# A change to a kernel

A Trainium2 kernel in Tile. Each change is traced through the code before it is run; then its result is given, and at the end why.

## The inputs

From the reference program:

~~~python
D_MODEL = 1024
BATCH = 1
SEQ = 512
DEPTH = 1
D_MIX = D_MODEL
D_POOL = D_MIX // 2
D_CONV = D_MIX - D_POOL
POOL_WINDOWS = (2, 4, 8, 16)
N_POOL_GROUPS = len(POOL_WINDOWS)
POOL_GROUP_DIM = D_POOL // N_POOL_GROUPS
N_CONV_HEADS = 8
CONV_WIDTH = 3
D_IN_PROJ = D_POOL + 3 * D_CONV
N_EXPERTS = 32
TOP_K = 4
D_FF = D_MODEL
SWIGLU_LIMIT = 7.0
SWIGLU_ALPHA = 1.702
EXPERT_BLOCK = 128
PLE_DIM = 256
DEEPNORM_ALPHA = (2.0 * DEPTH) ** 0.25
DEEPNORM_BETA = (8.0 * DEPTH) ** -0.25
LN_EPS = 1e-5
kernel_name = "hybrid_pool_shortconv_moe_deepnorm"
_first_inputs = setup_inputs
_narrow_inputs = setup_inputs
~~~

The reference program's inputs, by name, type and shape:

~~~text
x: float32 [1, 512, 1024]
p: float32 [1, 1, 512, 256]
w_in: float32 [1, 1024, 2048]
pool_mix: float32 [1, 4, 128, 128]
pool_scale: float32 [1, 512]
conv_w: float32 [1, 3, 512]
w_out: float32 [1, 1024, 1024]
ln1_g: float32 [1, 1024]
ln1_b: float32 [1, 1024]
router_w: float32 [1, 1024, 32]
router_b: float32 [1, 32]
w_gate_up: float32 [1, 32, 1024, 2048]
b_gate_up: float32 [1, 32, 2048]
w_down: float32 [1, 32, 1024, 1024]
b_down: float32 [1, 32, 1024]
ln2_g: float32 [1, 1024]
ln2_b: float32 [1, 1024]
ple_proj: float32 [1, 256, 1024]
ple_gate_w: float32 [1, 1024, 1024]
ple_gate_b: float32 [1, 1024]
ln3_g: float32 [1, 1024]
ln3_b: float32 [1, 1024]
~~~

## The kernel

This version passes the check below.

~~~python
import math
from collections import deque
from contextlib import ExitStack
from functools import partial
import concourse.bass as bass
import concourse.tile as tile
from concourse import mybir
from concourse._compat import with_exitstack
F32 = mybir.dt.float32
F32R = mybir.dt.float32r
BF16 = mybir.dt.bfloat16
I32 = mybir.dt.int32
AF = mybir.ActivationFunctionType
ALU = mybir.AluOpType
PSUM = bass.MemoryType.PSUM
DRAM = bass.MemoryType.DRAM
RIGHT = "right"
P = 128
S = 512
NT = S // P
D = 1024
ND = D // P
E = 32
TOPK = 4
F = 1024
CAP = 96
PLE = 256
ALPHA = 2.0 ** 0.25
EPS = 1e-5
LIMIT = 7.0
SW_ALPHA = 1.702
WINDOWS = (2, 4, 8, 16)
AHEAD = 5, 4, 3
SPARE = 1
RING = 14
WARM_START, WARM_ROUTE, WARM_END = (13, 2, 3), (2, 2, 2), (8, 3)
TURN1 = 5
EMBED = 18
MAXOV = 32
NB = (S + CAP - 1) // CAP - 1
SENT = -3.0e38
@with_exitstack
def tile_layer(ctx: ExitStack, tc: tile.TileContext, x, p, w_in, pool_mix, pool_scale, conv_w, w_out,
               ln1_g, ln1_b, router_w, router_b, w_gate_up, b_gate_up, w_down, b_down,
               ln2_g, ln2_b, ple_proj, ple_gate_w, ple_gate_b, ln3_g, ln3_b, out):
    nc = tc.nc
    cp = ctx.enter_context(tc.tile_pool(name="cp", bufs=1))
    dram = ctx.enter_context(tc.tile_pool(name="dram", bufs=1, space=DRAM))
    ps = ctx.enter_context(tc.tile_pool(name="ps", bufs=1, space=PSUM))
    arena = nc.alloc_sbuf_tensor("arena", [P, (RING + NT - 1) * 2048], F32)
    base0 = nc.lookup_mls(arena).memorylocations[0].addr
    def at(name, b, dtype, n=2048, offset=0):
        return nc.alloc_sbuf_tensor_at(name, [P, n], dtype, offset=base0 + 8192 * b + 4 * offset).ap()
    ring = [[at(f"ring{b}{t}", b, t) for t in (F32, F32R)] for b in range(RING + NT - 1)]
    x1d = dram.tile([S, D], F32, name="x1d")
    acc = dram.tile([S + CAP, D], F32, name="acc")
    def big(n=P):
        return ps.tile([n, 2, 512], F32, tag="big", name="big", bufs=3)
    def tr(shape):
        return ps.tile(shape, F32, tag="tr", name="tr", bufs=2)
    chunks = []
    def add(src, shape):
        chunks.append((src, shape))
        return len(chunks) - 1
    raws, parts, owned = {}, {}, {}
    free, late, extra = deque(range(RING)), deque(), deque()
    nloaded, nsplit, used, lookahead, limit = [0], [0], [0], [AHEAD[0]], [0]
    def take(dtype, *kinds):
        b = next(k for k in kinds if k).popleft()
        return (b[0].tile([P, 2048], dtype, tag=b[1], name="chunk") if type(b) is tuple else ring[b][dtype == F32R]), b
    def give(*bs):
        for b in bs:
            (extra if type(b) is tuple else free if b < RING else late).append(b)
    def load(queue=nc.sync, *kinds):
        j = nloaded[0]
        src, shape = chunks[j]
        t, b = take(F32, *(kinds or (free,)))
        t = t[:, :shape[0] * shape[1]].rearrange("p (a b) -> p a b", a=shape[0])
        raws[j] = t, b
        queue.dma_start(t, src)
        nloaded[0] += 1
    def split(later=False):
        j = nsplit[0]
        t, b = raws.pop(j)
        a, b_ = chunks[j][1]
        more = [extra, late] if j < last_split else []
        hi, b1 = take(F32R, *more, free)
        lo, b2 = take(F32R, *more[1:], free) if type(b) is tuple else (ring[b][1], b)
        hi, lo = (q[:, :a * b_].rearrange("p (a b) -> p a b", a=a) for q in (hi, lo))
        nc.scalar.copy(hi, t)
        second = partial(nc.vector.tensor_sub, lo, t, hi.bitcast(F32))
        if not later:
            second()
        parts[j] = hi, lo
        owned[j] = b1, b2
        if b != b2:
            give(b)
        nsplit[0] += 1
        return second
    def room(j):
        two = len(free) + (len(late) if j < last_split else 0)
        return two + (len(extra) if j < last_split else 0), two
    def splittable():
        n, two = room(nsplit[0])
        moved = type(raws[nsplit[0]][1]) is tuple
        return n > moved and two >= moved
    def fill(queue=nc.sync):
        while nloaded[0] < limit[0]:
            n = max(0, used[0] + lookahead[0] - nsplit[0])
            moved = sum(type(r[1]) is tuple for j, r in raws.items() if j < used[0] + lookahead[0])
            all_, two = room(nsplit[0])
            early = nloaded[0] < last_more
            if early and late and two > moved and all_ > n + moved:
                load(queue, late)
            elif free and two > moved and all_ > n + moved:
                load(queue, free)
            elif early and extra and all_ > n + moved + SPARE and two >= moved:
                load(queue, extra)
            else:
                break
    def done(j, queue=nc.sync, keep=0):
        bs = owned.pop(j)
        give(*bs[keep:])
        used[0] = j + 1
        fill(queue)
        return bs[:keep]
    def splits(n=E):
        while n and nsplit[0] < min(limit[0], used[0] + lookahead[0]):
            if nloaded[0] == nsplit[0]:
                load()
            if not splittable():
                break
            split()
            n -= 1
            fill()
    def ahead(j, keep=0):
        kept = done(j, keep=keep)
        splits()
        return kept
    def more(*bs, queue=nc.sync):
        give(*bs)
        fill(queue)
    wi = w_in[0].rearrange("(k p) c -> p k c", p=P)
    order_in = [0, 1, 4, 6, 2, 5, 7, 3]
    c_in = [[add(wi[:, :, b * P:(b + 1) * P], (8, P)) for b in (0, 1)]]
    c_in += [[add(wi[:, :, j * 256:(j + 1) * 256], (8, 256))] for j in order_in[1:]]
    wo = w_out[0].rearrange("(k p) c -> p k c", p=P)
    c_out = [add(wo[:, 2 * j:2 * j + 2, :], (2, 1024)) for j in range(4)]
    c_gu, c_dn = {}, {}
    def add_gu(e):
        g = w_gate_up[0, e].rearrange("(k p) c -> p k c", p=P)
        c_gu[e] = [add(g[:, k:k + 1, :], (1, 2048)) for k in range(8)]
    def add_dn(e):
        g = w_down[0, e].rearrange("(k p) c -> p k c", p=P)
        c_dn[e] = [add(g[:, 2 * k:2 * k + 2, :], (2, 1024)) for k in range(4)]
    for e in range(E):
        add_gu(e)
        if e:
            add_dn(e - 1)
    add_dn(E - 1)
    c_pp = add(ple_proj[0].rearrange("(k p) c -> p k c", p=P), (2, 1024))
    last_more, last_split = c_gu[EMBED - 3][0], c_gu[EMBED - 2][0]
    limit[0] = len(chunks) + 2
    wg = ple_gate_w[0].rearrange("(k p) c -> p k c", p=P)
    c_pg = [add(wg[:, 2 * j:2 * j + 2, :], (2, 1024)) for j in range(4)]
    def keep_warm(n, a, b, o=None):
        o = big()[:, 0, :b.shape[-1]] if o is None else o
        for _ in range(n):
            nc.tensor.matmul(o, a, b, start=True, stop=True)
    def mm3(o, ah, al, bh, bl, start, stop, a_late=False):
        first, last = ((ah, bl), (al, bh)) if a_late else ((al, bh), (ah, bl))
        nc.tensor.matmul(o, *first, start=start, stop=False)
        nc.tensor.matmul(o, ah, bh, start=False, stop=False)
        nc.tensor.matmul(o, *last, start=False, stop=stop)
    warm = cp.tile([1, 1], F32, name="warm")
    nc.vector.memset(warm, 0.0)
    nc.scalar.copy(warm, warm)
    tmp = tc.alloc_tile_pool(name="tmp", bufs=1, side=RIGHT)
    jp = tmp.tile([P, P], I32, name="jp")
    nc.gpsimd.iota(jp, pattern=[[1, P]], base=0, channel_multiplier=-1)
    ident = cp.tile([P, P], F32, name="ident")
    nc.vector.tensor_scalar(ident, jp, 0.0, None, op0=ALU.is_equal)
    before = cp.tile([P, P], BF16, name="before")
    nc.vector.tensor_scalar(before, jp, 0.0, None, op0=ALU.is_gt)
    ones = cp.tile([P, P], BF16, name="ones")
    nc.vector.memset(ones, 1.0)
    iota1 = cp.tile([P, CAP], F32, name="iota1")
    nc.gpsimd.iota(iota1, pattern=[[1, CAP]], base=1, channel_multiplier=0, allow_small_or_imprecise_dtypes=True)
    pcol = cp.tile([P, 1], F32, name="pcol")
    nc.gpsimd.iota(pcol, pattern=[[0, 1]], base=0, channel_multiplier=1, allow_small_or_imprecise_dtypes=True)
    mhalf = cp.tile([P, 1], F32, name="mhalf")
    nc.gpsimd.memset(mhalf, -0.5)
    spare = cp.tile([P, 2], F32, name="spare")
    nc.vector.tensor_scalar(spare[:, 0:1], pcol, float(S), None, op0=ALU.add)
    nc.vector.tensor_scalar(spare[:, 1:2], spare[:, 0:1], -1.0, None, op0=ALU.mult)
    sel = cp.tile([P, 16], F32R, name="sel")
    sel0 = tmp.tile([P, 16, 1], F32, name="sel0")
    nc.vector.tensor_reduce(sel0, ident.rearrange("p (k e) -> p e k", e=16), axis=mybir.AxisListType.X, op=ALU.add)
    nc.vector.tensor_copy(sel, sel0.rearrange("p a b -> p (a b)"))
    second_rows = cp.tile([P, 1, 1], F32, name="second_rows")
    rows4 = tmp.tile([P, 4, 1], F32, name="rows4")
    nc.vector.tensor_reduce(rows4, ident.rearrange("p (k e) -> p k e", k=4)[:, :, 16:], axis=mybir.AxisListType.X, op=ALU.add)
    nc.vector.tensor_reduce(second_rows, rows4.rearrange("p a b -> p b a"), axis=mybir.AxisListType.X, op=ALU.add)
    second_rows = second_rows[:, 0]
    nc.vector.tensor_scalar(second_rows, second_rows, -1.0, None, op0=ALU.mult)
    tmp.release()
    rk1 = cp.tile([P, NT, E], F32, name="rk1")
    mask = cp.tile([P, NT, E], BF16, name="mask")
    aux = cp.tile([P, NT, E, 6], BF16, name="aux")
    gates = cp.tile([P, NT, E], F32, name="gates")
    idxg = cp.tile([CAP, E], I32, name="idxg")
    idxs = cp.tile([CAP, E], I32, name="idxs")
    gs = cp.tile([CAP, E], F32, name="gs")
    bsp = cp.tile([P, F], F32R, name="bsp")
    for i in range(NT):
        nc.gpsimd.memset(aux[:, i, :, 0], float(i * P))
        nc.vector.tensor_copy(aux[:, i, :, 1], pcol.to_broadcast([P, E]))
        nc.gpsimd.memset(aux[:, i, :, 2], 1.0)
    ovl = cp.tile([P, 2, MAXOV], F32, name="ovl")
    ovi = cp.tile([1, MAXOV], I32, name="ovi")
    novi = cp.tile([1, 1], I32, name="novi")
    HALVES = (slice(0, 512), slice(512, D))
    class Norm:
        def __init__(self, x, g, b, work, pool, eps=EPS, by_piece=False):
            self.x, self.g, self.b, self.work, self.eps, self.n = x, g, b, work, eps, 0
            self.mv = pool.tile([P, 6], F32, tag="mv", name="mv", bufs=2)
            self.st = pool.tile([P, 3, 6], F32, tag="st", name="st", bufs=2) if by_piece else None
        def piece(self, r, a, scale, b):
            x, st = self.x[:, r], self.st
            sums = {} if st else {"accum_out": self.mv[:, self.n:self.n + 1]}
            nc.vector.scalar_tensor_tensor(x, a, scale, b, op0=ALU.mult, op1=ALU.add, **sums)
            if st:
                nc.vector.bn_stats(st[:, self.n], x)
            self.n += 1
        def rest(self, junk=None, then=None, between=()):
            mv, x, w = self.mv, self.x, self.work
            if self.st:
                nc.vector.bn_aggr(mv[:, 2:4], self.st[:, :self.n])
                mean, op, var = mv[:, 2:3], ALU.subtract, (mv[:, 3:4], 1.0)
            else:
                nc.vector.tensor_scalar(mv[:, 2:3], mv[:, 0:1], mv[:, 1:2], -1.0 / D, op0=ALU.add, op1=ALU.mult)
                nc.scalar.activation(junk, x, AF.Square, bias=mv[:, 2:3], accum_out=mv[:, 3:4])
                mean, op, var = mv[:, 2:3], ALU.add, (mv[:, 3:4], 1.0 / D)
                for r, h in zip(HALVES, w):
                    nc.vector.scalar_tensor_tensor(h, x[:, r], mean, self.g[:, r], op0=op, op1=ALU.mult)
            nc.vector.tensor_scalar(mv[:, 4:5], var[0], var[1], self.eps, op0=ALU.mult, op1=ALU.add)
            nc.gpsimd.tensor_tensor(mv[:, 5:6], mv[:, 4:5], mhalf, op=ALU.pow)
            for f in between:
                f()
            if self.st:
                for r, h in zip(HALVES, w):
                    nc.vector.scalar_tensor_tensor(h, x[:, r], mean, self.g[:, r], op0=op, op1=ALU.mult)
            for r, h in zip(HALVES, w):
                nc.vector.scalar_tensor_tensor(x[:, r], h, mv[:, 5:6], self.b[:, r], op0=ALU.mult, op1=ALU.add)
                if then:
                    then(r)
    def transposed(src, n, put):
        for h in range(2):
            t = tr([P, 4, n])
            for k in range(4):
                nc.tensor.transpose(t[:, k, :], src[:, (4 * h + k) * P:(4 * h + k + 1) * P], ident[:n, :n])
            put(h, t)
    def gather(e):
        xg = mp2.tile([P, F], F32, tag="sg", name="xg")[:CAP]
        nc.gpsimd.indirect_dma_start(out=xg, out_offset=None, in_=x1d,
                                     in_offset=bass.IndirectOffsetOnAxis(ap=idxg[:, e:e + 1], axis=0))
        return xg
    def two_parts(tag, pool, bufs=1):
        hi, lo = (pool.tile([P, ND, CAP], F32R, tag=tag + n, name=tag + n, bufs=bufs) for n in "hl")
        def put(h, t):
            nc.scalar.copy(hi[:, 4 * h:4 * h + 4], t)
            nc.vector.tensor_sub(lo[:, 4 * h:4 * h + 4], t, hi[:, 4 * h:4 * h + 4].bitcast(F32))
        return (hi, lo), put
    def split_t(src, tag, pool, bufs):
        both, put = two_parts(tag, pool, bufs)
        transposed(src, CAP, put)
        return both
    def act(gp, up, work):
        gp, up = (q.rearrange("p a b -> p (a b)") for q in (gp, up))
        gm, h = work("gm"), work("h")
        nc.vector.tensor_scalar(gm, gp, LIMIT, None, op0=ALU.min)
        yield h
        nc.scalar.copy(h, up)
        nc.gpsimd.tensor_scalar(h, h, LIMIT, -LIMIT, op0=ALU.min, op1=ALU.max)
        yield
        sg = work("sg")
        nc.scalar.activation(sg, gm, AF.Sigmoid, scale=SW_ALPHA)
        yield
        nc.vector.tensor_mul(gm, gm, sg)
        yield
        nc.vector.scalar_tensor_tensor(h, h, 1.0, gm, op0=ALU.add, op1=ALU.mult)
    def emit(o, gate, idx, y, halves=False):
        if halves:
            nc.scalar.activation(y[:, :512], o[:, 0], AF.Copy, scale=gate)
            nc.vector.tensor_scalar(y[:, 512:], o[:, 1], gate, None, op0=ALU.mult)
        else:
            nc.scalar.activation(y, o.rearrange("p a b -> p (a b)"), AF.Copy, scale=gate)
        nc.gpsimd.indirect_dma_start(out=acc, out_offset=bass.IndirectOffsetOnAxis(ap=idx, axis=0), in_=y,
                                     in_offset=None, compute_op=ALU.add)
    by_hand = tc.manual_schedule()
    by_hand.__enter__()
    pro = tc.alloc_tile_pool(name="pro", bufs=1)
    y = [at(f"y{i}", RING + i, F32R) if i < NT - 1 else pro.tile([P, 2 * D], F32R, name="y") for i in range(NT)]
    y = [[t[:, k * D:(k + 1) * D].rearrange("p (c t) -> p c t", c=ND) for k in range(2)] for t in y]
    with tc.tile_pool(name="mix", bufs=1, side=RIGHT) as q:
        cols16 = q.tile([16, P], F32, name="cols16")
        pmix = q.tile([P, 4, P], F32, name="pmix")
        rcnt = q.tile([P, 16], F32, name="rcnt")
        nc.vector.reciprocal(rcnt, iota1[:, :16])
        xh = q.tile([P, ND, S], F32R, name="xh")
        xl = q.tile([P, ND, S], F32R, name="xl")
        with tc.tile_pool(name="xin", bufs=1, side=RIGHT) as xp:
            xs = [xp.tile([P, D], F32, tag="xs", name="xs", bufs=NT) for _ in range(NT)]
            load()
            for i in range(NT):
                nc.sync.dma_start(xs[i], x[0, i * P:(i + 1) * P, :])
                if i == 1:
                    load()
            load()
            nc.sync.dma_start(cols16[:12], conv_w[0].rearrange("k (j p) -> (k j) p", p=P))
            nc.sync.dma_start(cols16[12:16], pool_scale[0].rearrange("(j p) -> j p", p=P))
            nc.sync.dma_start(pmix, pool_mix[0].rearrange("g c d -> c g d"))
            fill()
            def turned(i):
                def put(h, t):
                    o = (slice(None), slice(4 * h, 4 * h + 4), slice(i * P, (i + 1) * P))
                    nc.scalar.copy(xh[o], t)
                    nc.vector.tensor_sub(xl[o], t, xh[o].bitcast(F32))
                transposed(xs[i], P, put)
            def columns(o, cs, b, ts_, between={}):
                wh, wl = (parts[cs[b]] if len(cs) == 2 else (q[:, :, b * P:(b + 1) * P] for q in parts[cs[0]]))
                for k in range(ND):
                    if k in between:
                        turned(between[k])
                    mm3(o[:, b, ts_], wh[:, k], wl[:, k], xh[:, k, ts_], xl[:, k, ts_], k == 0, k == ND - 1,
                        a_late=True)
            splits(1)
            keep_warm(WARM_START[0], ident, ident)
            turned(0)
            keep_warm(WARM_START[1], ident, ident)
            turned(1)
            splits(1)
            keep_warm(WARM_START[2], ident, ident)
            o1 = big()
            columns(o1, c_in[0], 0, slice(0, 256), {4: 2})
            columns(o1, c_in[0], 1, slice(0, 256), {2: 3})
            for b in range(2):
                columns(o1, c_in[0], b, slice(256, S))
            splits()
        tcol = tr([P, 16])
        nc.tensor.transpose(tcol, cols16, ident[:16, :16])
        cols = q.tile([P, 16], F32, name="cols")
        nc.vector.tensor_copy(cols, tcol)
        wp = tc.alloc_tile_pool(name="wide", bufs=1, side=RIGHT)
        mh, ml = (bsp[:, k * 512:(k + 1) * 512].rearrange("p (g d) -> p g d", g=4) for k in range(2))
        nc.scalar.copy(mh, pmix)
        nc.vector.tensor_sub(ml, pmix, mh.bitcast(F32))
        def wide(tag):
            return wp.tile([P, 16 + S], F32, tag=tag, name=tag, bufs=4)
        held = {}
        def pool_sums(g, o):
            v = wide("v")
            nc.gpsimd.memset(v[:, :16], 0.0)
            nc.scalar.copy(v[:, 16:], o)
            s, step = v, 1
            while step < WINDOWS[g]:
                s2 = wide("s")
                nc.gpsimd.memset(s2[:, :16], 0.0)
                (nc.vector if g % 2 else nc.gpsimd).tensor_add(s2[:, 16:], s[:, 16:], s[:, 16 - step:16 + S - step])
                s, step = s2, 2 * step
            held["s", g] = s, v
        def pool_diff(g):
            w = WINDOWS[g]
            s, v = held.pop(("s", g))
            d = v[:, 16:]
            nc.vector.scalar_tensor_tensor(d[:, w - 1:], s[:, 15 + w:], 1.0 / w, d[:, w - 1:],
                                           op0=ALU.mult, op1=ALU.subtract)
            nc.vector.tensor_mul(s[:, 16:15 + w], s[:, 16:15 + w], rcnt[:, :w - 1])
            nc.vector.tensor_sub(d[:, :w - 1], s[:, 16:15 + w], d[:, :w - 1])
            held["d", g] = d
        def mixed(c, v):
            for i, (yh, yl) in enumerate(y):
                ts_ = slice(i * P, (i + 1) * P)
                nc.scalar.copy(yh[:, c], v[:, ts_])
                nc.vector.tensor_sub(yl[:, c], v[:, ts_], yh[:, c].bitcast(F32))
        def pool_parts(g):
            mixed(g, held["d", g])
        def pool_map(g):
            t = tr([P, S])
            d = held.pop(("d", g))
            for i, (yh, yl) in enumerate(y):
                mm3(t[:, i * P:(i + 1) * P], mh[:, g], ml[:, g], yh[:, g], yl[:, g], True, True)
            nc.scalar.activation(d, t, AF.Copy, scale=cols[:, 12 + g:13 + g])
            mixed(g, d)
        def conv_gate(m, o):
            held[m] = wide("v")
            nc.scalar.copy(held[m][:, :S], o)
        def conv(m, o):
            u, t = wide("s"), held[m][:, :S]
            nc.gpsimd.memset(u[:, :2], 0.0)
            nc.vector.tensor_mul(u[:, 2:2 + S], o, t)
            nc.vector.tensor_scalar(t, u[:, :S], cols[:, m:m + 1], None, op0=ALU.mult)
            for k in (1, 2):
                nc.vector.scalar_tensor_tensor(t, u[:, k:k + S], cols[:, 4 * k + m:4 * k + m + 1], t,
                                               op0=ALU.mult, op1=ALU.add)
        def conv_out(m, o):
            v = held.pop(m)[:, :S]
            nc.vector.tensor_mul(v, o, v)
            mixed(4 + m, v)
        pools, ready = [], []
        for j, cs in zip(order_in, c_in):
            o = o1 if len(cs) == 2 else big()
            for b in range(2):
                if len(cs) == 1:
                    columns(o, cs, b, slice(0, S))
            for m in ready:
                pool_map(m)
            for f in (pool_diff, pool_parts):
                for m in pools:
                    f(m)
            pools, ready = [], pools
            for b in (1, 0):
                kind, m = divmod(2 * j + b, 4)
                (pool_sums, conv_out, conv_gate, conv)[kind](m, o[:, b])
                if kind == 0:
                    pools.append(m)
            for c in cs:
                parts.pop(c)
                done(c)
            splits()
        wp.release()
    mp2 = tc.alloc_tile_pool(name="moe2", bufs=1, side=RIGHT)
    more2 = tc.alloc_tile_pool(name="more2", bufs=1, side=RIGHT)
    pb = tc.alloc_tile_pool(name="route", bufs=1, side=RIGHT)
    x1 = [mp2.tile([P, D], F32, tag=n, name="x1") for n in ("gm", "h")]
    more((more2, "m0"))
    early = [more2.tile([P, 2, D], F32, tag=f"m{k}", name="early") for k in (1, 2, 3)]
    g1, b1, xt_, braw, x1a, x1b = (t[:, k] for t in early for k in range(2))
    x1 += [x1a, x1b]
    for i in range(NT):
        nc.gpsimd.dma_start(x1[i], x[0, i * P:(i + 1) * P, :])
    rw = pb.tile([P, ND, E], F32, name="rw")
    rb = pb.tile([P, E], F32, name="rb")
    nc.scalar.dma_start(g1, ln1_g.to_broadcast([P, D]))
    nc.scalar.dma_start(b1, ln1_b.to_broadcast([P, D]))
    for k in range(8):
        nc.scalar.dma_start(braw[16 * k:16 * k + 16].rearrange("p (s c) -> p s c", s=2),
                            b_gate_up[0].rearrange("(s e) c -> e s c", s=2)[:, :, (k // 2) * 512:(k // 2 + 1) * 512])
    nc.scalar.dma_start(rw, router_w[0].rearrange("(k p) e -> p k e", p=P))
    nc.scalar.dma_start(rb, router_b.to_broadcast([P, E]))
    nc.gpsimd.dma_start(acc[S:, :], x1[NT - 1][:CAP])
    lv = cp.tile([P, NT, E + 8], F32, name="lv")
    gsp = cp.tile([P, NT, 3, E], F32R, name="gsp")
    m8 = cp.tile([P, NT, 2, 8], F32, name="m8")
    nc.gpsimd.memset(lv[:, :, E:], SENT)
    nc.gpsimd.memset(m8[:, :, 1], SENT)
    mix, xts, lgs = {}, {}, {}
    work = [mp2.tile([P, ND, CAP], F32, tag=n, name="work").rearrange("p a b -> p (a b)") for n in ("hh", "hl")]
    def project(i, between={}):
        o = big()
        mix[i] = o
        yh, yl = y[i]
        order = [(c, n) for c in range(ND - 2) for n in range(2)] + [(c, n) for n in range(2) for c in range(ND - 2, ND)]
        for q, (c, n) in enumerate(order):
            wh, wl = parts[c_out[c // 2]]
            ns = slice(n * 512, (n + 1) * 512)
            mm3(o[:, n], yh[:, c], yl[:, c], wh[:, c % 2, ns], wl[:, c % 2, ns], c == 0, c == ND - 1)
            for f, m in between.get(q / 2, ()):
                f(m)
            if i == NT - 1 and q % 4 == 3:
                parts.pop(c_out[q // 4])
                if q < 12:
                    done(c_out[q // 4])
    def norm(i, between=()):
        o = mix.pop(i)
        ln = Norm(x1[i], g1, b1, [t[:, :512] for t in work], pb, by_piece=i < NT - 1)
        for h, r in enumerate(HALVES):
            ln.piece(r, x1[i][:, r], ALPHA, o[:, h])
        ln.rest(o.rearrange("p a b -> p (a b)"), between=between)
        for to in (x1d, acc):
            nc.gpsimd.dma_start(to[i * P:(i + 1) * P, :], x1[i])
    def bias_parts(_):
        nc.vector.tensor_copy(bsp, braw)
        nc.vector.scalar_tensor_tensor(bsp, bsp.bitcast(F32), second_rows, braw, op0=ALU.mult, op1=ALU.add)
    def turn(i):
        xts[i] = xt_.rearrange("p (a b) -> p a b", a=ND)
        last = i == NT - 1
        transposed(x1[i], P, lambda h, t: (nc.vector.tensor_copy if last and h else nc.scalar.copy)(
            xts[i][:, 4 * h:4 * h + 4], t))
    def route(i):
        xt, lgt = xts.pop(i), tr([E, P])
        for k in range(ND):
            nc.tensor.matmul(lgt, rw[:, k], xt[:, k], start=k == 0, stop=k == ND - 1)
        lgs[i] = mp2.tile([P, F], F32, tag="sg", name="lt")[:E, :P]
        nc.scalar.copy(lgs[i], lgt)
    def choose(i):
        lg = tr([P, E])
        nc.tensor.transpose(lg, lgs.pop(i), ident[:E, :E])
        nc.vector.tensor_add(lv[:, i, :E], lg, rb)
        m = pb.tile([P, 8], F32, tag="m", name="m", bufs=2)
        nc.vector.max(m, lv[:, i, :E])
        nc.vector.tensor_copy(m8[:, i, 1, :TOPK], m[:, :TOPK])
        lr = pb.tile([P, E + 8], F32, tag="lr", name="lr", bufs=2)
        nc.vector.match_replace(lr, in_to_replace=m8[:, i, 1], in_values=lv[:, i], imm_value=3.0e38)
        nc.vector.tensor_tensor(mask[:, i], lr[:, :E], lv[:, i, :E], op=ALU.not_equal)
    def rank(i):
        rk = tr([P, E])
        for k in range(i):
            nc.tensor.matmul(rk, ones, mask[:, k], start=k == 0, stop=False)
        nc.tensor.matmul(rk, before, mask[:, i], start=i == 0, stop=True)
        nc.vector.scalar_tensor_tensor(rk1[:, i], rk, 1.0, mask[:, i], op0=ALU.add, op1=ALU.mult)
    def weigh():
        ex, rs = (mp1.tile([P, NT, E], F32, tag=t, name=t) for t in ("ex", "rs"))
        sm = mp1.tile([P, 2, NT, 1], F32, tag="sm", name="sm")
        g, a = gates, aux
        nc.vector.tensor_sub(ex, lv[:, :, :E], m8[:, :, 1, 0:1].to_broadcast([P, NT, E]))
        nc.scalar.activation(ex, ex, AF.Exp)
        nc.vector.tensor_mul(ex, ex, mask)
        nc.vector.tensor_reduce(sm[:, 0], ex, axis=mybir.AxisListType.X, op=ALU.add)
        nc.vector.reciprocal(sm[:, 1], sm[:, 0])
        nc.vector.scalar_tensor_tensor(g, ex, 1.0 / ALPHA, sm[:, 1].to_broadcast([P, NT, E]), op0=ALU.mult, op1=ALU.mult)
        nc.vector.tensor_copy(gsp[:, :, 0], g)
        nc.scalar.copy(gsp[:, :, 2], g)
        nc.vector.tensor_sub(gsp[:, :, 1], g, gsp[:, :, 0].bitcast(F32))
        nc.vector.tensor_copy(a[:, :, :, 3], g)
        nc.vector.tensor_sub(rs, g, a[:, :, :, 3])
        nc.vector.tensor_copy(a[:, :, :, 4], rs)
        nc.vector.tensor_sub(ex, rs, a[:, :, :, 4])
        nc.vector.tensor_copy(a[:, :, :, 5], ex)
    def onehot(dst, e_ap):
        nc.vector.tensor_tensor(dst, iota1.rearrange("p (a b) -> p a b", a=1).to_broadcast([P, NT, CAP]),
                                e_ap.to_broadcast([P, NT, CAP]), op=ALU.is_equal)
    def decode(tab, n, og, osc, ogt, pool):
        sb = pool.tile([CAP, n, 6], F32, tag="tabsb", name="tabsb", bufs=2)
        wk = pool.tile([CAP, n, 3], F32, tag="tabwk", name="tabwk", bufs=2)
        nc.vector.tensor_copy(sb, tab)
        nc.vector.tensor_add(wk[:, :, 0], sb[:, :, 0], sb[:, :, 1])
        nc.vector.tensor_copy(og, wk[:, :, 0])
        nc.vector.scalar_tensor_tensor(wk[:, :, 1], sb[:, :, 2], spare[:CAP, 1:2], wk[:, :, 0],
                                       op0=ALU.mult, op1=ALU.add)
        nc.vector.tensor_scalar(osc, wk[:, :, 1], spare[:CAP, 0:1], None, op0=ALU.add)
        nc.vector.tensor_add(wk[:, :, 2], sb[:, :, 5], sb[:, :, 4])
        nc.vector.tensor_add(ogt, wk[:, :, 2], sb[:, :, 3])
    def tables(e0, pool):
        oh = []
        for e in (e0, e0 + 1):
            oh.append(pool.tile([P, NT, CAP], BF16, tag="oh", name="oh", bufs=2))
            onehot(oh[-1], rk1[:, :, e:e + 1])
            yield
        tab = tr([CAP, 2, 6])
        for e in range(2):
            for i in range(NT):
                nc.tensor.matmul(tab[:, e], oh[e][:, i], aux[:, i, e0 + e], start=i == 0, stop=i == NT - 1)
        es = slice(e0, e0 + 2)
        decode(tab, 2, idxg[:, es], idxs[:, es], gs[:, es], pool)
    def first(e, pool):
        oh = pool.tile([P, NT, CAP], BF16, tag="oh", name="oh", bufs=2)
        onehot(oh, rk1[:, :, e:e + 1])
        yield
        tab = tr([CAP, 1])
        for i in range(NT):
            for c in range(2):
                nc.tensor.matmul(tab, oh[:, i], aux[:, i, e, c:c + 1], start=i + c == 0, stop=i + c == NT)
        nc.vector.tensor_copy(idxg[:, e:e + 1], tab)
    def further():
        ct = tr([P, E])
        for i in range(NT):
            nc.tensor.matmul(ct, ones, mask[:, i], start=i == 0, stop=i == NT - 1)
        work = mp2.tile([P, F], F32, tag="gm", name="work")
        n = NB * E
        fl, sm, zr, ej, bj, cnt, p1, ov = (work[:, a:b] for a, b in (
            (0, n), (n, 2 * n), (2 * n, 3 * n), (3 * n, 4 * n), (4 * n, 5 * n), (5 * n, 5 * n + E),
            (5 * n + E, 5 * n + E + 1), (5 * n + E + 1, 5 * n + E + 3)))
        nc.vector.tensor_copy(cnt, ct)
        for b in range(NB):
            nc.vector.tensor_scalar(fl[:, b * E:(b + 1) * E], cnt, float(CAP * (b + 1)), None, op0=ALU.is_gt)
        nc.vector.memset(zr, 0.0)
        nc.vector.tensor_tensor_scan(sm, fl, zr, 0.0, op0=ALU.add, op1=ALU.add)
        nc.gpsimd.iota(ej.rearrange("p (a b) -> p a b", a=NB), pattern=[[0, NB], [1, E]], base=0,
                       channel_multiplier=0, allow_small_or_imprecise_dtypes=True)
        nc.gpsimd.iota(bj.rearrange("p (a b) -> p a b", a=NB), pattern=[[CAP, NB], [0, E]], base=CAP,
                       channel_multiplier=0, allow_small_or_imprecise_dtypes=True)
        nc.vector.tensor_scalar(p1, pcol, 1.0, None, op0=ALU.add)
        nc.vector.scalar_tensor_tensor(zr, sm, p1, fl, op0=ALU.is_equal, op1=ALU.mult)
        for k, src in enumerate((ej, bj)):
            nc.vector.scalar_tensor_tensor(fl, zr, 1.0, src, op0=ALU.mult, op1=ALU.mult, accum_out=ov[:, k:k + 1])
        yield
        yield
        ovt = tr([P, 2, MAXOV])
        for k in range(2):
            nc.tensor.matmul(ovt[:, k], ov[:MAXOV, k:k + 1].to_broadcast([MAXOV, P]), ident[:MAXOV, :MAXOV],
                             start=True, stop=True)
        nc.vector.tensor_copy(ovl, ovt)
        nc.vector.tensor_copy(ovi, ovl[:1, 0])
        nc.vector.tensor_copy(novi, sm[:1, n - 1:])
    oh0 = [work[i // 2][:, 512 + i % 2 * CAP:512 + (i % 2 + 1) * CAP] for i in range(NT)]
    x0 = []
    def hot(i):
        nc.vector.tensor_scalar(oh0[i], iota1, rk1[:, i, 0:1], None, op0=ALU.is_equal)
    def pick(i):
        if i == 0:
            x0.extend(big()[:, 0] for _ in range(2))
        for k in range(ND):
            nc.tensor.matmul(x0[k // 4][:, k % 4 * CAP:(k % 4 + 1) * CAP], x1[i][:, k * P:(k + 1) * P], oh0[i],
                             start=i == 0 and k % 4 == 0, stop=i == NT - 1 and k % 4 == 3)
    project(0)
    norm(0)
    project(1, {3: [(bias_parts, 0)]})
    more(RING + 1)
    norm(1)
    project(2, {0: [(turn, 0)], 2: [(route, 0)], 4: [(choose, 0)]})
    more(RING + 2)
    norm(2)
    project(3, {0: [(turn, 1)], 2: [(route, 1)], 3: [(rank, 0)], 4: [(choose, 1), (turn, 2)],
                5: [(rank, 1), (hot, 0), (hot, 1), (splits, 1), (route, 2)], 6: [(choose, 2)]})
    pro.release()
    pick(0)
    pick(1)
    def between():
        rank(2)
        hot(2)
        pick(2)
    norm(3, [between])
    more((more2, "m1"))
    done(c_out[3])
    lookahead[0] = AHEAD[1]
    turn(3)
    second = split(later=True)
    route(3)
    more((more2, "m2"))
    keep_warm(WARM_ROUTE[0], bsp[:, :P], bsp[:, :512])
    choose(3)
    keep_warm(WARM_ROUTE[1], bsp[:, :P], bsp[:, :512])
    rank(3)
    keep_warm(WARM_ROUTE[2], bsp[:, :P], bsp[:, :512])
    hot(3)
    pick(3)
    more((more2, "m3"))
    pb.release()
    mp1 = tc.alloc_tile_pool(name="moe1", bufs=1)
    both, put = two_parts("h", mp2)
    xT = {0: both}
    for h in range(2):
        put(h, x0[h][:, :4 * CAP].rearrange("p (a b) -> p a b", a=4))
    lookahead[0] = AHEAD[2]
    xg = {}
    yos = [at(f"yo{k}", RING, F32, D, k * D) for k in range(2)]
    first1 = first(1, mp1)
    next(first1)
    second()
    def further_blocks():
        op = tc.alloc_tile_pool(name="further", bufs=1)
        cell = {n: mp2.tile([P, F], F32, tag=n, name="cell") for n in ("gm", "sg", "h")}
        cell["at"], cell["ht"] = (mp2.tile([P, ND, CAP], F32, tag=n, name="cell") for n in ("hh", "hl"))
        wt, b = take(F32, free)
        wt = [wt[:, :F], wt[:, F:]]
        free.append(b)
        for names in ((("yo", D),),
                      (("oh", NT * CAP), ("sl", NT * E),
                       ("em", E), ("rke", NT), ("gte", NT), ("ax", 3 * NT), ("sb", 4), ("ix", 2), ("cur", 2),
                       ("one", CAP))):
            t, at_ = op.tile([P, sum(w for _, w in names)], F32, name=names[0][0]), 0
            for n, w in names:
                cell[n] = t[:, at_:at_ + w]
                at_ += w
        nov = nc.values_load(novi, min_val=0, max_val=MAXOV)
        with tc.For_i(0, nov, 1) as it:
            ev = nc.values_load(ovi[:, bass.ds(it, 1)], min_val=0, max_val=E - 1)
            cur = cell["cur"]
            nc.vector.tensor_copy(cur[:, 0:1], ovl[:, 0, bass.ds(it, 1)])
            nc.vector.tensor_copy(cur[:, 1:2], ovl[:, 1, bass.ds(it, 1)])
            em = cell["em"]
            nc.vector.tensor_scalar(em, iota1[:, :E], -1.0, cur[:, 0:1], op0=ALU.add, op1=ALU.is_equal)
            emb = em.rearrange("p (a b) -> p a b", a=1)
            sl = cell["sl"].rearrange("p (a b) -> p a b", a=NT)
            rke = cell["rke"].rearrange("p (a b) -> p a b", b=1)
            nc.vector.tensor_mul(sl, rk1, emb.to_broadcast([P, NT, E]))
            nc.vector.tensor_reduce(rke, sl, axis=mybir.AxisListType.X, op=ALU.add)
            nc.vector.tensor_scalar(rke, rke, cur[:, 1:2], None, op0=ALU.subtract)
            gte = cell["gte"].rearrange("p (a b) -> p a b", b=1)
            nc.vector.tensor_mul(sl, gates, emb.to_broadcast([P, NT, E]))
            nc.vector.tensor_reduce(gte, sl, axis=mybir.AxisListType.X, op=ALU.add)
            ax = cell["ax"].rearrange("p (a b) -> p a b", b=3)
            for i in range(NT):
                nc.vector.tensor_scalar(ax[:, i, 0:1], pcol, float(i * P), None, op0=ALU.add)
            nc.vector.memset(ax[:, :, 1], 1.0)
            nc.vector.tensor_copy(ax[:, :, 2:3], gte)
            oh = cell["oh"].rearrange("p (a b) -> p a b", a=NT)
            nc.vector.tensor_tensor(oh, iota1.rearrange("p (a b) -> p a b", a=1).to_broadcast([P, NT, CAP]),
                                    rke.to_broadcast([P, NT, CAP]), op=ALU.is_equal)
            tab = tr([CAP, 3])
            for i in range(NT):
                nc.tensor.matmul(tab, oh[:, i], ax[:, i], start=i == 0, stop=i == NT - 1)
            sb = cell["sb"][:CAP]
            nc.vector.tensor_copy(sb[:, :3], tab)
            ix = cell["ix"][:CAP].bitcast(I32)
            nc.vector.tensor_copy(ix[:, 0:1], sb[:, 0:1])
            nc.vector.scalar_tensor_tensor(sb[:, 3:4], sb[:, 1:2], spare[:CAP, 1:2], sb[:, 0:1],
                                           op0=ALU.mult, op1=ALU.add)
            nc.vector.tensor_scalar(ix[:, 1:2], sb[:, 3:4], spare[:CAP, 0:1], None, op0=ALU.add)
            xo = cell["yo"][:CAP]
            nc.gpsimd.indirect_dma_start(out=xo, out_offset=None, in_=x1d,
                                         in_offset=bass.IndirectOffsetOnAxis(ap=ix[:, 0:1], axis=0))
            at = cell["at"]
            transposed(xo, CAP, lambda h, t: nc.vector.tensor_copy(at[:, 4 * h:4 * h + 4], t))
            one = cell["one"][:1]
            nc.vector.memset(one, 1.0)
            gp, up = big(CAP), big(CAP)
            for q, o in enumerate((gp, up)):
                bo = wt[q][:1]
                nc.sync.dma_start(bo, b_gate_up[0, bass.ds(ev, 1), q * F:(q + 1) * F])
                for n in range(2):
                    nc.tensor.matmul(o[:, n], one, bo[:, n * 512:(n + 1) * 512], start=True, stop=False)
            for k in range(ND):
                for q, o in enumerate((gp, up)):
                    nc.sync.dma_start(wt[q], w_gate_up[0, bass.ds(ev, 1), k * P:(k + 1) * P, q * F:(q + 1) * F]
                                      .rearrange("a p c -> p (a c)"))
                    for n in range(2):
                        nc.tensor.matmul(o[:, n], at[:, k], wt[q][:, n * 512:(n + 1) * 512],
                                         start=False, stop=k == ND - 1)
            h, *_ = act(gp, up, lambda n: cell[n][:CAP])
            ht = cell["ht"]
            transposed(h, CAP, lambda hh, t: nc.vector.tensor_copy(ht[:, 4 * hh:4 * hh + 4], t))
            o = big(CAP)
            for k in range(ND):
                nc.sync.dma_start(wt[k % 2], w_down[0, bass.ds(ev, 1), k * P:(k + 1) * P, :].rearrange("a p c -> p (a c)"))
                for n in range(2):
                    nc.tensor.matmul(o[:, n], ht[:, k], wt[k % 2][:, n * 512:(n + 1) * 512], start=k == 0, stop=k == ND - 1)
            emit(o, sb[:, 2:3], ix[:, 1:2], cell["yo"][:CAP])
        op.release()
    def embed_parts():
        nc.scalar.copy(pgb, graw)
        nc.vector.tensor_sub(pgb[32:], graw[32:], pgb[32:].bitcast(F32))
        for i in range(NT):
            yield
            t = tr([P, 2, P])
            for k in range(2):
                nc.tensor.transpose(t[:, k], pt[:, i, k * P:(k + 1) * P], ident)
            nc.scalar.copy(ph[:, i], t)
            nc.vector.tensor_sub(pl[:, i], t, ph[:, i].bitcast(F32))
    def embed(i):
        wh, wl = parts[c_pp]
        o = big()
        for n in range(2):
            ns = slice(n * 512, (n + 1) * 512)
            for k in range(2):
                mm3(o[:, n], ph[:, i, k], pl[:, i, k], wh[:, k, ns], wl[:, k, ns], k == 0, k == 1)
        return o
    def embedded(i, o, copy=nc.scalar.copy):
        copy(ple[i], o.rearrange("p a b -> p (a b)"))
    hs, hT = {}, {}
    def down(e, after={}, between={}):
        ah, al = hT.pop(e)
        o = big(CAP)
        for j in range(4):
            wh, wl = parts.pop(c_dn[e][j])
            for n in range(2):
                ns = slice(n * 512, (n + 1) * 512)
                for b in range(2):
                    k = 2 * j + b
                    mm3(o[:, n], ah[:, k], al[:, k], wh[:, b, ns], wl[:, b, ns], k == 0, k == ND - 1)
                for f in between.get((j, n), ()):
                    f()
            if e == E - 2 and j == 2:
                done(c_dn[e][j])
            elif e < E - 1 or j < 3:
                ahead(c_dn[e][j])
            for f in after.get(j, ()):
                f()
        emit(o, gs[:, e:e + 1], idxs[:, e:e + 1], yos[e % 2][:CAP], e == E - 1)
        if e == E - 1:
            done(c_dn[e][-1])
    def last_turn():
        hT[E - 1] = split_t(hs.pop(E - 1), "x", mp1, 1)
    def prepare():
        nc.scalar.copy(bd, b3[:96])
        nc.vector.tensor_sub(bd[64:], b3[64:96], bd[64:].bitcast(F32))
        for i in range(NT):
            yield
            gt = tr([96, P])
            nc.tensor.transpose(gt, gsp[:, i].rearrange("p a b -> p (a b)").bitcast(F32), ident)
            nc.scalar.copy(gt_[:96, i * P:(i + 1) * P], gt)
    steps, kept = iter(()), ()
    for e in range(E):
        ah, al = xT.pop(e)
        gp, up = big(CAP), big(CAP)
        halves = [(gp, 0, 0), (gp, 1, 512), (up, 0, 1024), (up, 1, 1536)]
        for o, n, c in halves:
            r, s = slice(c // 16, c // 16 + 32), slice(e // 16 * 512, e // 16 * 512 + 512)
            nc.tensor.matmul(o[:, n], sel[r, e % 16:e % 16 + 1].to_broadcast([32, CAP]), bsp[r, s],
                             start=True, stop=False)
        for k in range(ND):
            wh, wl = parts.pop(c_gu[e][k])
            for o, n, c in halves:
                cs = slice(c, c + 512)
                mm3(o[:, n], ah[:, k], al[:, k], wh[:, 0, cs], wl[:, 0, cs], False, k == ND - 1)
            if (e, k) == (E - 1, ND - 1):
                done(c_gu[e][k])
            elif k < ND - 1 or e:
                kept = ahead(c_gu[e][k], int(e == E - 1 and k == 0))
            if kept:
                (after_b,), kept = kept, ()
                gt_ = at("gt", after_b, F32R, S)
            if e == 0 and k == 0:
                next(first1, None)
                xg[1] = gather(1)
            if e == 0 and k == 1:
                weigh()
            if e == 0 and k == TURN1:
                xT[1] = split_t(xg.pop(1), "x", mp1, 1)
            if e and k == 2:
                hT[e - 1] = split_t(hs.pop(e - 1), "h", mp2, 1)
            if k == (0 if e == E - 1 else 1):
                steps = (tables(2, mp1) if e == 0 else tables(0, mp1) if e == 1 else
                         tables(e + 2, mp1) if e % 2 == 0 and e + 2 < E else
                         further() if e == 5 else prepare() if e == E - 1 else iter(()))
            if k in ((0, 1, 4, 5, 6) if e == E - 1 else (1, 2, 4 if e else 6)):
                next(steps, None)
            if (e, k) == (EMBED + 1, 0):
                embed_steps = embed_parts()
            if (e, k) in ((EMBED + 1, 0), (EMBED + 1, 4), (EMBED + 1, 5), (EMBED + 3, 4), (EMBED + 3, 5)):
                next(embed_steps, None)
        last = e == E - 1
        if e and not last:
            xT[e + 1] = split_t(xg.pop(e + 1), "x", mp1, 1)
        steps_h = act(gp, up, lambda n: mp2.tile([P, F], F32, tag=n, name=n)[:CAP])
        hs[e] = next(steps_h)
        next(steps_h)
        if last:
            splits()
        if e == 0:
            ahead(c_gu[0][-1])
        def multiply(steps_h=steps_h):
            next(steps_h)
        def gather_next(e=e):
            if e + 2 < E:
                xg[e + 2] = gather(e + 2)
        def finish(steps_h=steps_h):
            next(steps_h, None)
        if last:
            limit[0] = len(chunks)
            down(e - 1, {0: [finish] * 3}, {(3, 0): [last_turn]})
        elif e:
            down(e - 1, {0: [multiply], 1: [multiply, gather_next], 2: [finish]})
        else:
            multiply()
            multiply()
            gather_next()
            finish()
        if e == EMBED - 1:
            spare_tiles = [more2.tile([P, 2, D], F32, tag=f"m{k}", name="after") for k in range(4)]
            ple = [t[:, k] for t in spare_tiles[:2] for k in range(2)]
            g2, b2 = spare_tiles[2][:, 0], spare_tiles[2][:, 1]
            pt, graw = spare_tiles[3][:, 0].rearrange("p (a b) -> p a b", a=NT), spare_tiles[3][:64, 1]
            assert len(late) == NT - 2 and len(extra) == 4
            pgb = at("pgb", RING + 1, F32R, D)[:64]
            ph, pl = (at(f"p{k}", RING + 2, F32R, D, k * D).rearrange("p (i k t) -> p i k t", i=NT, k=2) for k in range(2))
            nc.gpsimd.memset(graw, 0.0)
            nc.gpsimd.dma_start(pt, p[0, 0].rearrange("(i p) c -> p i c", p=P))
            for h in (0, 32):
                nc.gpsimd.dma_start(graw[h:h + 1], ple_gate_b)
            nc.gpsimd.dma_start(g2, ln2_g.to_broadcast([P, D]))
            nc.gpsimd.dma_start(b2, ln2_b.to_broadcast([P, D]))
        if e == EMBED + 1:
            g3, b3 = spare_tiles[3][:, 0], spare_tiles[3][:, 1]
            bd = at("bd", RING + 1, F32R, D, D)[:96]
            for k in range(3):
                nc.gpsimd.dma_start(b3[32 * k:32 * k + 32], b_down[0])
    later = []
    down(E - 1, {2: [lambda: later.append(split(later=True))]})
    embedded(0, embed(0), nc.vector.tensor_copy)
    lookahead[0] = 5
    later.append(split(later=True))
    o = embed(1)
    later.append(split(later=True))
    embedded(1, o)
    later[0]()
    keep_warm(WARM_END[0], bsp[:, :P], bsp[:, :512], tr([P, 512]))
    mp1.release()
    further_blocks()
    tp2 = tc.alloc_tile_pool(name="tail", bufs=1)
    ws = [parts.pop(c) for c in c_pg]
    x2 = [mp2.tile([P, D], F32, tag=n, name="x2") for n in ("gm", "sg", "h")] + [tp2.tile([P, D], F32, name="x2")]
    for i in range(NT):
        for queue, r in zip((nc.sync, nc.scalar), HALVES) if i == 0 else ((nc.sync, slice(0, D)),):
            queue.dma_start(x2[i][:, r], acc[i * P:(i + 1) * P, r])
    nc.sync.dma_start(g3, ln3_g.to_broadcast([P, D]))
    nc.sync.dma_start(b3, ln3_b.to_broadcast([P, D]))
    xp, ln3, added = {}, {}, {}
    work3 = [at(f"work3{k}", after_b, F32, 512, 512 * (k + 1)) for k in range(2)]
    def combine(i):
        o = added[i] = big()
        for n in range(2):
            ns = slice(n * 512, (n + 1) * 512)
            nc.tensor.matmul(o[:, n], gt_[:96, i * P:(i + 1) * P], bd[:, ns], start=True, stop=True)
    def second(i):
        o = added.pop(i)
        ln = Norm(x2[i], g2, b2, [tp2.tile([P, 512], F32, name=f"work{n}", bufs=1) for n in range(2)], tp2, EPS / ALPHA ** 2)
        for n, r in enumerate(HALVES):
            ln.piece(r, x2[i][:, r], 1.0, o[:, n])
        ln.rest(o.rearrange("p a b -> p (a b)"))
    def turn2(i):
        b = free.popleft()
        q = [at(f"turned{i}{k}", b, F32R, 512, 512 * k).rearrange("p (a b) -> p a b", a=4) for k in range(4)]
        xp[i] = q
        def put(h, t):
            nc.scalar.copy(q[h], t)
            nc.vector.tensor_sub(q[2 + h], t, q[h].bitcast(F32))
        transposed(x2[i], P, put)
    def gate(i, c0, c1, between=None):
        q, junk = xp[i], big()
        o = junk[:, 0, :c1 - c0]
        nc.tensor.matmul(o, sel[:64, 0:1].to_broadcast([64, P]), pgb[:, c0:c1], start=True, stop=False)
        for a, b in ((0, 0), (2, 0), (0, 1)):
            if a and between:
                between()
            for k in range(ND):
                nc.tensor.matmul(o, q[a + k // 4][:, k % 4], ws[k // 2][b][:, k % 2, c0:c1], start=False,
                                 stop=b == 1 and k == ND - 1)
        sg = mp2.tile([P, ND, CAP], F32, tag=("hh", "hl")[c0 // 256 % 2 or c0 // 512], name="sg")
        sg = sg.rearrange("p a b -> p (a b)")[:, :c1 - c0]
        nc.scalar.activation(sg, o, AF.Sigmoid)
        return sg, junk
    def gated(i, c0, c1, sg):
        r = slice(c0, c1)
        if c0 == 0:
            ln3[i] = Norm(x2[i], g3, b3, work3, tp2, by_piece=i == NT - 1)
        nc.vector.tensor_mul(sg, sg, ple[i][:, r])
        ln3[i].piece(r, x2[i][:, r], ALPHA, sg)
    def third(i, junk):
        def store(r):
            nc.sync.dma_start(out[0, i * P:(i + 1) * P, r], x2[i][:, r])
        ln3[i].rest(junk.rearrange("p a b -> p (a b)"), store)
    combine(0)
    o2 = embed(2)
    embedded(2, o2)
    combine(1)
    o3 = embed(3)
    keep_warm(WARM_END[1], bsp[:, :P], bsp[:, :512], tr([P, 512]))
    later[1]()
    second(0)
    embedded(3, o3)
    parts.pop(c_pp)
    done(c_pp)
    turn2(0)
    later[2]()
    second(1)
    for i in range(NT):
        more_tiles, last = i + 1 < NT, i == NT - 1
        sg, _ = gate(i, 0, 512)
        if i and more_tiles:
            turn2(i + 1)
        gated(i, 0, 512, sg)
        if i == 0:
            sg, junk = gate(i, 512, 1024, partial(turn2, 1))
        if i + 2 < NT:
            combine(i + 2)
            second(i + 2)
        for c0, c1 in ((512, 768), (768, 1024)) if last else ((512, 1024),):
            if i:
                sg, junk = gate(i, c0, c1)
            gated(i, c0, c1, sg)
        third(i, junk)
    by_hand.__exit__(None, None, None)
    for q in (tp2, more2, mp2):
        q.release()
_INS = ['x', 'p', 'w_in', 'pool_mix', 'pool_scale', 'conv_w', 'w_out', 'ln1_g', 'ln1_b', 'router_w', 'router_b',
        'w_gate_up', 'b_gate_up', 'w_down', 'b_down', 'ln2_g', 'ln2_b', 'ple_proj', 'ple_gate_w', 'ple_gate_b',
        'ln3_g', 'ln3_b']
_OUTS = [((1, 512, 1024), 'float32')]
def kernel(**inputs):
    import numpy as _np
    import concourse.bacc as _bacc
    import concourse.tile as _tile
    from concourse import mybir as _mybir
    from concourse.bass_utils import run_bass_kernel_spmd as _run
    nc = _bacc.Bacc("TRN2", target_bir_lowering=False, num_devices=1)
    arrays, args = {}, []
    for name in _INS:
        a = _np.ascontiguousarray(inputs[name])
        arrays[f"in_{name}_dram"] = a
        args.append(nc.dram_tensor(f"in_{name}_dram", a.shape, _mybir.dt.from_np(a.dtype), kind="ExternalInput").ap())
    for i, (shape, dtype) in enumerate(_OUTS):
        dt = _mybir.dt.from_np(_np.dtype(dtype))
        args.append(nc.dram_tensor(f"out_{i}_dram", shape, dt, kind="ExternalOutput").ap())
    with _tile.TileContext(nc) as tc:
        tile_layer(tc, *args)
    r = _run(nc, [arrays], core_ids=[0])
    got = tuple(r.results[0][f"out_{i}_dram"] for i in range(len(_OUTS)))
    return got[0]
~~~

## The check

Each version is built for the chip and then run in the instruction-level simulator with its race detector on. The run must end, and the outputs must be finite and agree with the reference within bounds. A version can fail by a data race, a semaphore race, a deadlock, NaN or inf, wrong values, a read of memory that it has not written, or a refusal by the build. The simulator fills memory that was never written with NaN and refuses most reads of bytes that still belong to an earlier tile. Tile gives a tile its slot at its first write; tiles of one tag take their slots in the order in which the code first writes them, while other ready work may be reordered; a deadlock over slots is found when the kernel is built. The race detector takes semaphore waits and drains, with what follows from them, as order. Queue order serves between TensorE's matmuls and transposes, except in the row-tile case below; on another engine it does not order a compute instruction's write after an earlier compute instruction's read, whatever the distance. It also counts as data races, when nothing orders them, two engines on one PSUM bank and 32-partition quadrant, reads included; two matmuls from different row tiles of one tiling mode into one bank and quadrant; and two Pool instructions in which different Q7 cores both read or both write the same 16 partitions, the cores being counted from each operand's start partition. A wait on an engine's compute instruction covers its earlier compute instructions. Most reads of SBUF or PSUM bytes last written under another tensor's name are refused, padding included.

## Change 1, to the kernel above

~~~diff
--- before.py
+++ after.py
@@ -301,6 +301,7 @@
     by_hand.__enter__()
     pro = tc.alloc_tile_pool(name="pro", bufs=1)
     y = [at(f"y{i}", RING + i, F32R) if i < NT - 1 else pro.tile([P, 2 * D], F32R, name="y") for i in range(NT)]
+    y012 = at("y012", RING, F32R, (NT - 1) * 2048).rearrange("p (i q) -> p i q", i=NT - 1)
     y = [[t[:, k * D:(k + 1) * D].rearrange("p (c t) -> p c t", c=ND) for k in range(2)] for t in y]
     with tc.tile_pool(name="mix", bufs=1, side=RIGHT) as q:
         cols16 = q.tile([16, P], F32, name="cols16")
@@ -388,8 +389,9 @@
         def pool_map(g):
             t = tr([P, S])
             d = held.pop(("d", g))
-            for i, (yh, yl) in enumerate(y):
-                mm3(t[:, i * P:(i + 1) * P], mh[:, g], ml[:, g], yh[:, g], yl[:, g], True, True)
+            dh, dl = (y012[:, :, k * D + g * P:k * D + (g + 1) * P] for k in range(2))
+            mm3(t[:, :S - P].rearrange("p (i t) -> p i t", t=P), mh[:, g], ml[:, g], dh, dl, True, True)
+            mm3(t[:, S - P:], mh[:, g], ml[:, g], y[-1][0][:, g], y[-1][1][:, g], True, True)
             nc.scalar.activation(d, t, AF.Copy, scale=cols[:, 12 + g:13 + g])
             mixed(g, d)
         def conv_gate(m, o):
~~~

### Trace

1. The diff, hunk by hunk.
- Hunk 1 adds `y012 = at("y012", RING, F32R, (NT - 1) * 2048)`, a hand-placed float32r tensor [128, 6144] in the arena, viewed as [128, 3, 2048]. It has no pool and no tag.
- Hunk 2, in `pool_map`, replaces four `mm3` calls of 128 columns by one `mm3` of 3×128 columns, whose moving operands `dh`, `dl` come from `y012`, and one of 128 columns from `y[-1]`. The output is the same `tr([P, S])` PSUM tile `t`.

2. Where does `y012` lie? `at` places it at `base0 + 8192 * b + 4 * offset`, with b = RING = 14. It covers bytes 114688 to 114688 + 24576 = 139264 past `base0`. The arena is (14 + 3) × 2048 × 4 = 139264 bytes, so the tensor ends exactly at the arena's end. `y0`, `y1` and `y2` start at 114688, 122880 and 131072, 8192 bytes each. `y012[:, i]` therefore covers the bytes of `y{i}` exactly. No new space is taken.

3. Do the indices select the right columns? The old `y[i][k][:, c]` is columns k·1024 + c·128 to +128 of block i. The new slice is `k * D + g * P` to `k * D + (g + 1) * P`. For g = 0, `dh` is 0:128 and `dl` is 1024:1152. For g = 1 they are 128:256 and 1152:1280, and for g = 3 they are 384:512 and 1408:1536. These match `yh[:, g]` and `yl[:, g]`. The output view of `t[:, :384]` is [128, 3, 128], with token tile i in columns i·128 onward, as before.

4. Are the operands legal? The moving operand has steps [2048, 3] and [1, 128] inside a row of 6144 elements, so no later dim leaves the row and the step is far below 32768. The output is 384 fp32 columns in one bank, under the limit of 512. The dtype is float32r, the same as the stationary `mh`, `ml`. No refusal by the build follows from the printed lines.

5. Does the accumulation hold? `t` is one 2 KiB bank. The first `mm3` issues three matmuls onto columns 0:384, with start on the first and stop on the last. The second `mm3` starts on columns 384:512. The Trainium skill, page "PSUM — Partial Sum Buffer", states that a first matmul clears the bits of the bank and not its data, and that matmuls complete in program order. The first group is finished before the second clears the bits, so its sums survive. `nc.scalar.activation(d, t, ...)` reads all 512 columns, each one written.

6. Who writes these bytes, under which name, before the first read? Running the loop over `order_in = [0, 1, 4, 6, ...]`:
- j = 0: `pool_sums` for m = 1, 0, so `pools = [1, 0]`.
- j = 1: `ready` is empty. `pool_diff` and `pool_parts` run for m = 1, 0, then `ready = [1, 0]` and `pools = [3, 2]`.
- j = 4: `pool_map(1)` is the first call, then `pool_map(0)`.
- j = 6: `pool_map(3)` and `pool_map(2)`, the last.

`pool_parts(1)` calls `mixed`, which writes `nc.scalar.copy(yh[:, c], v[:, ts_])` and `nc.vector.tensor_sub(yl[:, c], ...)`. For i = 0, 1, 2 these are views of the tensors `y0`, `y1`, `y2`. The name `y012` appears only in its allocation and in `dh, dl`, so no instruction writes under it. The first matmul of `pool_map(1)` is `(al, bh)`, that is `ml[:, 1]` against `dh`. It reads columns 128:256 of three blocks under `y012`, bytes last written under `y0`, `y1`, `y2`. The check refuses most reads of bytes last written under another tensor's name. This read meets that rule on every schedule. If it ran ahead of the writes, the bytes would be unwritten, which is the same class of fault.

7. Is the read ordered after those writes? The old matmuls read `yh`, `yl` under the writers' names, which gave the dependency. How Tile tracks two hand-placed tensors over one address is not printed. If it goes by name, the first `mm3` has no wait on the ScalarE and VectorE writes. Between them TensorE runs `columns` for j = 4, which waits on weight splits issued by `splits()` on both engines after `pool_parts`, if that chunk was split then. Such a wait covers earlier instructions, so a race is possible but not certain. The later overwrite in `mixed(g, d)` depends on `d`, which follows the matmuls through `t`, so that side is ordered.

8. The remaining operand, `y[-1]`, is read under its own tile's name exactly as `mixed` wrote it. That access is clean.

9. Weighing. Addresses, shapes and PSUM bits are sound. The name mismatch of step 6 is certain at the first matmul of `pool_map(1)`, and the race of step 7 is only possible. The forecast is a refused read of `y012`.

Verdict before the run: it reads memory that it has not written, or goes out of bounds (chance of passing: 5 in 100).

### Result

The version read memory that it had not written, or went out of bounds.

~~~text
RuntimeError: Attempt to read data for sbuf tensor y012_164 (id: 69) accessed memory that's potentially conflicting with
  - y0_160 (line 53, id: 65)
  - y1_161 (line 53, id: 66)
  - y2_162 (line 53, id: 67)
~~~

## Trying a fix

Step 6 found this fault: the refused read is `dh` or `dl`, under `y012_164` (id 69), and the three listed owners, ids 65, 66 and 67, are the names under which `mixed` wrote. One name must serve both; `more(RING + 1)` also moves behind `project(2)`.

~~~diff
--- before.py
+++ after.py
@@ -301,6 +301,6 @@
     by_hand.__enter__()
     pro = tc.alloc_tile_pool(name="pro", bufs=1)
-    y = [at(f"y{i}", RING + i, F32R) if i < NT - 1 else pro.tile([P, 2 * D], F32R, name="y") for i in range(NT)]
     y012 = at("y012", RING, F32R, (NT - 1) * 2048).rearrange("p (i q) -> p i q", i=NT - 1)
+    y = [y012[:, i] if i < NT - 1 else pro.tile([P, 2 * D], F32R, name="y") for i in range(NT)]
     y = [[t[:, k * D:(k + 1) * D].rearrange("p (c t) -> p c t", c=ND) for k in range(2)] for t in y]
     with tc.tile_pool(name="mix", bufs=1, side=RIGHT) as q:
@@ -609,7 +609,7 @@
     norm(0)
     project(1, {3: [(bias_parts, 0)]})
-    more(RING + 1)
     norm(1)
     project(2, {0: [(turn, 0)], 2: [(route, 0)], 4: [(choose, 0)]})
+    more(RING + 1)
     more(RING + 2)
     norm(2)
~~~

Writes, pool matmuls and projections now share the tensor `y012`. Both `more` calls follow `project(2)`, its last reader, so loads over its bytes can wait for it. `norm(1)` and `project(2)` touch no ring counter, so chunks keep their slots, and no bytes are added. The residual risk is Tile's handling of the wider tensor's overlap with `ring15`, `ring16` and `yo0`. Chance of passing: 87 in 100.

The patched version passed the check.

The run confirms that one name for writer and reader cures the fault; the patched version was not run on a chip. The moved call is a separate matter. A load over the old bytes of `y1` now lies over `y012`, whose last use is in `project(2)`; behind the moved call such a load comes after that use.

## Why change 1 failed

The rule comes from the check as stated: most reads of bytes last written under another tensor's name are refused. In the kernel before the change, the matmuls of `pool_map` read `yh[:, g]` and `yl[:, g]` under the writers' names, which protected them.

The addresses are the intended ones, so a chip would be harmed only if the matmul lacked a wait on those writes. The printed code does not settle that, and it was not run.

The trace in hindsight. Step 6 decided it: "The name `y012` appears only in its allocation and in `dh, dl`", set against the writes of `mixed`. The byte range of step 2, the columns of step 3 and the loop order of step 6 hold when recounted. The patched version keeps the same slices and PSUM groups, which supports steps 3 to 5 in the simulator. Step 7 rested on how Tile tracks aliased tensors; the first run stopped on the refused read, and the patched version no longer has the alias.

To carry over. When a change adds a second hand-placed tensor over bytes that already have a name, check for each read, under either name, that the bytes it reads were last written under that same name.
